# A change to a kernel

A Trainium2 kernel in raw Bass. Each change is traced through the code before it is run; then its result is given, and at the end why.

## The inputs

From the reference program:

~~~python
D_MODEL = 1024
BATCH = 1
SEQ = 256
DEPTH = 1
DEC_BATCH = 8
DEC_SEQ = 1
PAST_LEN = 2048
PAGE_SIZE = 128
CONV_CH = 384
CONV_WIDTH = 31
DIL_GROUPS = ((128, 1), (512, 4), (2048, 16))
DIL_HPG = 4
DIL_HEAD_DIM = 32
DIL_HEADS = 12
DIL_WIDTH = 384
MOBA_HEADS = 4
MOBA_HEAD_DIM = 64
MOBA_WIDTH = 256
MOBA_BLOCK = 256
MOBA_TOP_K = 3
MOBA_Q_CHUNK = 32
FF_HIDDEN = 4 * D_MODEL
N_BRANCH = 3
REL_BUCKETS = 32
REL_MAX_EXACT = 16
REL_MAX_DIST = 2048
N_ATT_HEADS = DIL_HEADS + MOBA_HEADS
NORM_EPS = 1e-6
IN_COLS = 2 * CONV_CH + 3 * DIL_WIDTH + 3 * MOBA_WIDTH + N_BRANCH * D_MODEL
kernel_name = 'gated_parallel_conv_dilated_moba_decoder_step'
F32 = jnp.float32
~~~

The reference program's inputs, by name, type and shape:

~~~text
x_prompt: float32 [1, 256, 1024]
x_sample: float32 [8, 1, 1024]
state_conv: float32 [1, 8, 30, 384]
state_dil_k0: float32 [1, 8, 128, 4, 32]
state_dil_v0: float32 [1, 8, 128, 4, 32]
state_dil_k1: float32 [1, 8, 512, 4, 32]
state_dil_v1: float32 [1, 8, 512, 4, 32]
state_dil_k2: float32 [1, 8, 2048, 4, 32]
state_dil_v2: float32 [1, 8, 2048, 4, 32]
cache_k: float32 [1, 160, 128, 4, 64]
cache_v: float32 [1, 160, 128, 4, 64]
page_table: int32 [8, 16]
rel_bias: float32 [32, 16]
norm_mix_g: float32 [1, 1024]
w_in: float32 [1, 1024, 5760]
b_gate: float32 [1, 3072]
conv_w: float32 [1, 31, 384]
conv_b: float32 [1, 384]
conv_ln_g: float32 [1, 384]
conv_ln_b: float32 [1, 384]
w_conv_out: float32 [1, 384, 1024]
dil_qn_g: float32 [1, 32]
dil_kn_g: float32 [1, 32]
w_dil_out: float32 [1, 128, 1024]
moba_qn_g: float32 [1, 64]
moba_kn_g: float32 [1, 64]
w_moba_out: float32 [1, 256, 1024]
w_out: float32 [1, 1024, 1024]
norm_ffn_g: float32 [1, 1024]
w_ff1: float32 [1, 1024, 4096]
w_ff2: float32 [1, 4096, 1024]
~~~

## The kernel

This version passes the check below. Parts that the changes do not touch are left out, as marked.

~~~python
from contextlib import ExitStack
import concourse.bass as bass
import numpy as np
from concourse import mybir
F32 = mybir.dt.float32
F32R = mybir.dt.float32r
I32 = mybir.dt.int32
U32 = mybir.dt.uint32
ALU = mybir.AluOpType
ACT = mybir.ActivationFunctionType
AX = mybir.AxisListType
P = 128
D = 1024
KD = D // P
SEQ, NS = 256, 8
T = SEQ + NS
C, KC, TAPS = 384, 3, 31
HALO = TAPS - 1
# ... lines 19 to 24 left out
FF = 4 * D
# ... lines 26 to 28 left out
NEG = -1e30
TW = SEQ + P - 1
CHUNK_ORDER = [5, 6, 2, 3, 4, 1, 0] + list(range(7, 15))
UNITS = [3 * c + k for c in CHUNK_ORDER for k in range(3)]
# ... lines 33 to 38 stand in the diff
QK = [0, 1, 2, 3, 6, 7, 8, 9, 10, 11]
BATCHES = [(0, 1), (2, 3), (4, 5, 6), (7, 8, 9)]
BATCH = [b for b, qs in enumerate(BATCHES) for _ in qs]
MEAN_AT = {1.5: 0, 4: 1, 9: 2, 14: 3}
EXPAND_AT = {3: (0, 1), 6: (2, 3), 12: (4, 5), 14: (6,), 17.5: (7, 8), 19.5: (9,)}
OFF, _n = {}, 0
for _k, _w in (("ident", P), ("eps", 1), ("sub8", 1), ("ones", P), ("sum32", DH), ("sum64", DH),
# ... lines 46 to 54 left out
for _k, _w in (("g_mix", KD), ("g_ffn", KD), ("b_gate", 3 * KD), ("conv_w", KC * TAPS), ("conv_b", KC),
# ... lines 56 to 64 left out
def shape_constants():
    c = np.zeros((P, NCONST), np.float32)
    p = np.arange(P)
    def put(name, a):
        lo, hi = OFF[name]
        c[:a.shape[0], lo:hi] = a.reshape(a.shape[0], hi - lo)
    put("ident", np.eye(P))
    put("ones", np.ones((P, P)))
# ... lines 73 to 105 left out
def build_layer(nc, A, O):
# ... lines 107 to 109 left out
    with ExitStack() as ctx:
        place = [0]
        def sb(name, shape, dt=F32, at=None):
            size = int(np.prod(shape[1:])) * 4
            off = place[0] if at is None else at
            t = nc.alloc_sbuf_tensor_at(name, shape, dt, offset=base + off)
            end = -(-(off + size) // 32) * 32
            if at is None:
                place[0] = end
            assert end <= room, (name, end, room)
            return t
        def sem(name):
            return ctx.enter_context(nc.semaphore(name))
        xT = sb("xT", [P, KD, T])
        const = sb("const", [P, NCONST])
        param = sb("param", [P, NPARAM])
        squ = sb("squ", [P, 2, T])
        idle = squ[:, 0, 0:P]
        rx = sb("rx", [P, T])
# ... lines 129 to 132 left out
        acts = [sb(f"acts{k}", [P, KD, T], F32R) for k in range(2)]
        whi = [sb(f"whi{s}", [P, KD, P], F32R) for s in range(WR)]
# ... lines 135 to 148 left out
        el_at = place[0]
# ... lines 150 to 169 left out
        bias = sb("bias", [P, 92])
# ... lines 171 to 195 left out
        t2 = sb("t2", [P, 2, 32])
        nmax = sb("nmax", [P, 16])
        psum_ = sb("psum_", [P, 16])
# ... lines 199 to 205 stand in the diff
        ws = [[sb(f"ws{k}_{s}", [P, KD, P], F32R) for s in range(4)] for k in range(2)]
        rinv = sb("rinv", [P, T])
        rl = sb("rl", [P, 2, T])
# ... lines 209 to 211 left out
        fraw = [sb(f"fraw{s}", [P, 2 * D], at=raw_at + s * 2 * D * 4) for s in range(4)]
        wo_raw = [raw[2], sb("wo1", [P, 3 * D], at=qkv_at), sb("wo2", [P, 2 * D], at=el_at + 2048 * 4)]
        wo_lo = [rawlo[2], sb("wolo1", [P, 3 * D], F32R, at=qkv_at), sb("wolo2", [P, 2 * D], F32R, at=el_at + 2048 * 4)]
        ps = ctx.enter_context(nc.psum_tensor("ps", [P, 8, 512], F32))
        def cst(name, rows=P):
            return const[0:rows, OFF[name][0]:OFF[name][1]]
        def par(name, k=0):
            return param[:, POFF[name][0] + k:POFF[name][0] + k + 1]
        ident, ones = cst("ident"), cst("ones")
        ps_l = ps[:, 4:8, :].rearrange("p a b -> p (a b)")
        first_in, const_in, page_in, hot_in, small_in, state_in = (sem(n) for n in (
            "first_in", "const_in", "page_in", "hot_in", "small_in", "state_in"))
        unit_in = [sem(f"unit_in{u}") for u in range(3)]
        x_in = [sem(f"x_in{t}") for t in range(3)]
        w_in = [sem(f"w_in{s}") for s in range(3)]
        wo_in = [sem(f"wo_in{s}") for s in range(2)]
        kv_in = [sem(f"kv_in{s}") for s in range(3)]
        e_in = [sem(f"e_in{s}") for s in range(2)]
        fw_in = [sem(f"fw_in{s}") for s in range(4)]
        rows_out, sk_in, sv_in = sem("rows_out"), sem("sk_in"), sem("sv_in")
        tab_clear, tab_in = sem("tab_clear"), sem("tab_in")
        stored, conv_stored, copied, y_stored = sem("stored"), sem("conv_stored"), sem("copied"), sem("y_stored")
        x_squared, x_std, x_scaled, h_turned, h_ready = (sem(n) for n in (
            "x_squared", "x_std", "x_scaled", "h_turned", "h_ready"))
        x_turned, x_out_dve, x_out_act, idle_clear = (sem(n) for n in ("x_turned", "x_out_dve", "x_out_act", "idle_clear"))
        rows_made, bias_made, bias_copied = sem("rows_made"), sem("bias_made"), sem("bias_copied")
        idx_ready = sem("idx_ready")
        whi_ready, wlo_ready, hin_hi, m_hi = sem("whi_ready"), sem("wlo_ready"), sem("hin_hi"), sem("m_hi")
        m_sum, inv_ready = sem("m_sum"), sem("inv_ready")
        z_done, z_evac = sem("z_done"), sem("z_evac")
        sq_ready, ms_done, std_done, qn_done = sem("sq_ready"), sem("ms_done"), sem("std_done"), sem("qn_done")
        rstd_done, expanded = sem("rstd_done"), sem("expanded")
        q2_clear, q2_hi, q_split, pick_ready = sem("q2_clear"), sem("q2_hi"), sem("q_split"), sem("pick_ready")
        nat_done, nat_evac = sem("nat_done"), sem("nat_evac")
        qb_done, prod_done, kred_done = sem("qb_done"), sem("prod_done"), sem("kred_done")
        padded, u_ready, conv_done, tap_ready = sem("padded"), sem("u_ready"), sem("conv_done"), sem("tap_ready")
        conv_step = [sem(f"conv_step{c}") for c in range(KC)]
        dve = sem("dve_step")
        new_prod, new_ready, new_dot, new_read = sem("new_prod"), sem("new_ready"), sem("new_dot"), sem("new_read")
        rows_placed, route_ready, route_dot, sel_ready, sel_turned, selT_ready, sel_spread, sel_read = (sem(n) for n in (
            "rows_placed", "route_ready", "route_dot", "sel_ready", "sel_turned", "selT_ready", "sel_spread", "sel_read"))
        mc_ready, mc_turned, dg_ready, max_spread, sub_ready, exp_done, sum_ready, den_dot, den_read = (
            sem(n) for n in ("mc_ready", "mc_turned", "dg_ready", "max_spread", "sub_ready", "exp_done",
                             "sum_ready", "den_dot", "den_read"))
        pvd_done, pvm_done, so_ready = sem("pvd_done"), sem("pvm_done"), sem("so_ready")
        vo_ready, vt_done, vod_ready, vd_turned, smz_clear = (sem(n) for n in (
            "vo_ready", "vt_done", "vod_ready", "vd_turned", "smz_clear"))
        mean_done, xc_ready, csq_ready, var_done, cstd, cy_ready, cyn, csg, cact_ready = (sem(n) for n in (
# ... lines 260 to 266 stand in the diff
        hi_ready, lo_ready, ff_done, bank_free = (sem(n) for n in (
            "hi_ready", "lo_ready", "ff_done", "bank_free"))
        ahi_ready, ra_ready, a_ready = sem("ahi_ready"), sem("ra_ready"), sem("a_ready")
        y_added, y_turned, y_evac = sem("y_added"), sem("y_turned"), sem("y_evac")
# ... lines 271 to 283 left out
        def out_part(k, tiles):
            return tiles[k][:, :].rearrange("p (k n) -> p k n", n=min(C, D - k * C))
        def rawb(c):
            return raw[c % 3][:, :].rearrange("p (k n) -> p k n", n=D)
# ... lines 288 to 302 left out
        PLACE_AT, WARM_EXP_AT, AFFINE_AT = 22, 26, 42.5
        SCORES_AT = {31.5: 0, 33: 1, 38: 2}
        EXP_AT = {32.5: 0, 33.5: 1, 39.5: 2}
# ... lines 306 to 314 stand in the diff
                 41: 15, 43: 16}
        s_d, s_m = DH ** -0.5, ME ** -0.5
        state = [(A[f"state_dil_k{g}"], A[f"state_dil_v{g}"], O[f"dk{g}_s"], O[f"dv{g}_s"]) for g in range(3)]
        def raw_unit(u, low=False):
            if u < NU:
                part = raw3(u // 3, rawlo if low else raw)
            else:
                part = out_part((u - NU) // 3, wo_lo if low else wo_raw)
            return part[:, :, u % 3 * P:(u % 3 + 1) * P]
        def weights1(slot, u):
            return fraw[slot][:, :].rearrange("p (k n) -> p k n", n=2 * P)[:, :, u * P:(u + 1) * P]
        def weights2(slot, u):
            return fraw[slot][:, u * D:(u + 1) * D].rearrange("p (k n) -> p k n", n=P)
# ... lines 328 to 337 left out
        def tap_buffer(k):
            return rx[:, 0:SEQ] if k % 3 == 2 else squ[:, k % 3, 0:SEQ]
# ... lines 340 to 344 left out
        def sections(b):
            n, w = len(HEADS[b]), SUB[b]
            for k in range(2 * n):
                lo = k % n * 4 * w + k // n * 3 * w
                yield k, el[b % 2][:, lo:lo + (w if k >= n else 3 * w)]
        def square(q):
            return rx[:, :] if q % 3 == 2 else squ[:, q % 3]
# ... lines 352 to 362 left out
        def _(sp):
# ... lines 364 to 367 left out
            def load(c):
                if c >= 3:
                    last = c - 3
                    if last < 15:
                        sp.wait_ge(z_done, 3 * last + 3)
                    if c in (BR0, WO0):
                        sp.wait_ge(pvm_done, NS - 1)
                if c == 0:
                    for u in range(3):
                        k = CHUNK_ORDER[0] * C + u * P
                        sp.dma_start(raw_unit(u), w_in_v[:, :, k:k + P]).then_inc(unit_in[u], 16)
# ... lines 379 to 457 left out
            sp.wait_ge(br_done, KD)
            for s in range(4):
                if s == 3:
                    sp.wait_ge(wo_done, 3)
# ... lines 462 to 469 left out
            with sp.Fori(1, 4) as i:
                for s in range(4):
                    sp.wait_ge(lo_ready, i * 8 + 2 * s - 6)
# ... lines 473 to 481 left out
            for s in range(4):
                sp.wait_ge(lo_ready, 32 + 2 * s - 6)
                load_ff(0, s, True)
            copy_state(5)
            def load_and_store(i, copy):
                for s in range(4):
                    sp.wait_ge(lo_ready, i * 8 + 32 + 2 * s - 6)
# ... lines 489 to 503 left out
        def _(pool):
# ... lines 505 to 537 left out
            def low(u):
                pool.wait_ge(whi_ready, u + 1)
                pool.tensor_tensor(raw_unit(u, True), raw_unit(u), whi[u % WR][:, :, :].bitcast(F32), ALU.subtract
                                   ).then_inc(wlo_ready, 1)
            def new_products():
                pool.wait_ge(z_evac, U_B)
                pool.wait_ge(qn_done, len(QK))
                pool.tensor_tensor(pnd[:, :, :], qkv[:, U_DQ:U_DQ + 3, SEQ:T], qkv[:, U_DK:U_DK + 3, SEQ:T], ALU.mult).then_inc(new_prod, 1)
# ... lines 546 to 585 left out
        def _(pe):
# ... lines 587 to 616 left out
            def bias_tables():
# ... lines 618 to 628 left out
                pe.matmul(ps[:, 3, 76:92], ones[0:1, :], tab[0:1, :], start=True, stop=True).then_inc(bias_made, 1)
            def exact(out, u, ready, between=None):
                pe.wait_ge(whi_ready, u + 1)
                for k in range(KD):
                    if ready is not None:
                        pe.wait_ge(ready, k + 1)
                    for a in range(2):
                        pe.matmul(out, whi[u % WR][:, k], acts[a][:, k], start=k + a == 0, stop=False)
                if between is not None:
                    extras(between)
                pe.wait_ge(wlo_ready, u + 1)
                for k in range(KD):
                    ins = pe.matmul(out, raw_unit(u, True)[:, k], acts[0][:, k], start=False, stop=k == KD - 1)
                return ins
            def unit(j):
                if j >= 2:
                    pe.wait_ge(z_evac, j - 1)
                exact(ps[:, j % 2, 0:T], j, None if j else h_ready, j - 0.5).then_inc(z_done, 1)
# ... lines 647 to 667 left out
            def natural(i):
                kind, u, _ = NAT[i]
                bank = 2 + i % 2
# ... lines 671 to 695 left out
            def spread_query(n):
# ... lines 697 to 702 left out
                lo, hi = (384, 640) if n < NS else (0, 384)
                sel = pickq[:, n % NS:n % NS + 1].broadcast_to([2 * DH, P])
                pe.matmul(spread_bank(n), sel, q2[:, lo:hi], start=True, stop=True).then_inc(qb_done, 1)
# ... lines 706 to 713 left out
            def route():
                pe.wait_ge(route_ready, 1)
                pe.wait_ge(new_read, 4)
                pe.matmul(ps[0:32, 3, 384:392], rt[:, :], cst("blk"), start=True, stop=True).then_inc(route_dot, 1)
# ... lines 718 to 720 left out
            def spread_selection():
                pe.wait_ge(selT_ready, 1)
                pe.matmul(ps[:, 3, 424:456], cst("blkT", NB), selT[:, :], start=True, stop=True).then_inc(sel_spread, 1)
# ... lines 724 to 727 left out
            def spread_max():
                pe.wait_ge(dg_ready, 1)
                pe.matmul(ps[:, 3, 384:448], ones[0:64, :], dg[:, :], start=True, stop=True).then_inc(max_spread, 1)
            def denominators():
                pe.wait_ge(sum_ready, 2)
                pe.wait_ge(cstd, 1)
                pe.matmul(ps[:, 2, 0:64], ones, ssum[:, :], start=True, stop=True).then_inc(den_dot, 1)
# ... lines 735 to 771 left out
            def conv_mean():
                pe.wait_ge(conv_done, 1)
                for c in range(KC):
                    pe.wait_ge(conv_step[c], TAPS)
# ... lines 776 to 833 left out
            def branches(i):
                if i == 0:
                    pe.wait_ge(so_ready, 2)
                    pe.wait_ge(o_evac, 2)
# ... lines 838 to 844 stand in the diff
                for t in range(2):
                    pe.matmul(ps[:, b0 + 1, 0:T], rawb(BR1)[:, 1 + t, cols], oT[:, 1 + t], start=t == 0, stop=t == 1)
                if i == 0:
                    pe.wait_ge(cact_ready, 1)
                    pe.wait_ge(w_in[BR0 % 3], arrived[BR0])
                for t in range(KC):
                    ins = pe.matmul(ps[:, b0 + 2, 0:T], rawb(BR0)[:, t, cols], ca[:, t], start=t == 0, stop=t == KC - 1)
                ins.then_inc(br_done, 1)
# ... lines 853 to 864 stand in the diff
            warm(KD - 1, WARM[1])
            for i in range(KD):
                turn_h(i)
                if i in (2, 5):
                    warm(0, WARM[2])
            def extras(at):
# ... lines 871 to 898 left out
                if at in SUM_AT:
                    if SUM_AT[at] == 4:
                        turn_sums(0)
                    values_moba(SUM_AT[at])
                if at == DIL_AT:
                    values_dilated()
                if at == TURN_DIL_AT:
                    turn_dilated()
                if at == TURN_SUM_AT:
                    turn_sums(1)
                if at == MEAN_CONV_AT:
                    conv_mean()
                if at == VAR_CONV_AT:
                    conv_var()
                if at == DEN_AT:
                    denominators()
            for j in range(NU):
                unit(j)
                extras(j)
            for i in range(KD):
                branches(i)
# ... lines 920 to 941 stand in the diff
                    ins = pe.transpose(ps[0:n, 6 + m, t * P:(t + 1) * P], yT[:, m, t * P:t * P + n], ident)
                ins.then_inc(y_turned, 1)
            def second(i, first):
                for u in range(8):
                    m = u // 4
                    pe.wait_ge(lo_ready, i * 8 + u + 33)
# ... lines 948 to 950 left out
                    if first and u < 4:
                        pe.wait_ge(a_ready, k0 + KD + 2)
                    product(4 + m, u % 4, [[as_[b][:, k0 + k] for k in range(KD)] for b in range(2)],
                            u % 4 == 0, u % 4 == 3).then_inc(ff_done, 1)
                    if u == 1 and not first:
# ... lines 956 to 959 left out
            with pe.Fori(1, 4) as i:
# ... lines 961 to 963 left out
        def _(sc):
# ... lines 965 to 967 left out
            sc.activation(ssx[:, 6:7], cst("eps"), ACT.Sqrt)
            for k, t in enumerate((2, 0, 1)):
# ... lines 970 to 973 left out
                sc.activation(ssx[0:n, 3 + t:4 + t], ssx[0:n, t:t + 1], ACT.Sqrt, bias=cst("eps", n), scale=1.0 / D
                              ).then_inc(x_std, 1)
            sc.wait_ge(small_in, 16)
            def tables_out():
                sc.wait_ge(bias_made, 1)
                sc.copy(trow[:, :], ps[0:16, 2, 0:TW]).then_inc(rows_made, 1)
                sc.wait_ge(bias_made, 2)
                sc.copy(bias[:, :], ps[:, 3, 0:92]).then_inc(bias_copied, 2)
            def x_out(b):
                sc.wait_ge(x_turned, b + 2)
                sc.copy(xT[:, 2 * b:2 * b + 2, 0:SEQ], ps[:, b, :].rearrange("p (a c) -> p a c", a=2)
                        ).then_inc(x_out_act, 1)
            def high(u):
# ... lines 987 to 993 left out
                if WR <= u < NU + WR:
                    sc.wait_ge(z_done, u - WR + 1)
                elif u >= NU + WR:
                    sc.wait_ge(wo_done, u - NU - WR + 1)
                sc.copy(whi[u % WR][:, :, :], raw_unit(u)).then_inc(whi_ready, 1)
            x_out(0)
            x_out(1)
            for i in range(KD):
# ... lines 1002 to 1004 left out
                sc.activation(acts[0][:, i], ps[:, H_BANK[i], 0:T], ACT.Copy, scale=par("g_mix", i)).then_inc(hin_hi, 1)
# ... lines 1006 to 1009 left out
            def take(j):
# ... lines 1011 to 1016 left out
                if j in Q_UNITS:
# ... lines 1018 to 1021 left out
                    sc.copy(qkv[:, j, SEQ:T], z[:, SEQ:T]).then_inc(z_evac, 1)
# ... lines 1023 to 1031 left out
                if j < 15:
                    sc.copy(qkv[:, j], z).then_inc(z_evac, 1)
                elif j < U_A:
                    sc.activation(cb[:, j - U_B], z, ACT.Sigmoid).then_inc(z_evac, 1)
                elif j < U_G:
                    sc.copy(ca[:, j - U_A], z).then_inc(z_evac, 1)
                else:
                    sc.activation(gate_tile(j - U_G), z, ACT.Identity, bias=par("b_gate", j - U_G)).then_inc(z_evac, 1)
            def deviation(b):
# ... lines 1041 to 1044 left out
                sc.activation(stdc[0:r, b % 2], ps[0:r, 6, 0:T], ACT.Sqrt, bias=cst("eps", r)).then_inc(std_done, 1)
            def natural_out(i):
                kind, u, col = NAT[i]
                bank = 2 + i % 2
                sc.wait_ge(nat_done, i + 1)
                if i == 0:
                    sc.wait_ge(q2_clear, 1)
                    sc.wait_ge(const_in, 16)
                    sc.copy(pickq[:, :], cst("pickq", 2 * DH)).then_inc(pick_ready, 1)
                if kind == "q":
                    sc.copy(q2[0:NS, col:col + P], ps[0:NS, bank, 256:384]).then_inc(q2_hi, 1)
# ... lines 1056 to 1064 left out
                else:
                    off = {"k": 0, "v": 640, "u": 1280}[kind] + col
                    sc.copy(snat[:, off:off + P], ps[0:NS, bank, 256:384]).then_inc(nat_evac, 1)
            def place_rows():
                sc.wait_ge(qn_done, len(QK))
                sc.copy(ps[:, 7, 0:64], bias[:, 0:64])
                sc.copy(ps[:, 7, 64:64 + KC * TAPS], param[:, POFF["conv_w"][0]:POFF["conv_w"][1]]).then_inc(rows_placed, 1)
# ... lines 1072 to 1079 left out
            def sums_out(g):
# ... lines 1081 to 1083 left out
                sc.copy(vo[:, :], ps[:, 3, 256:512]).then_inc(vo_ready, 1)
            def dilated_out():
                sc.wait_ge(pvd_done, 1)
                sc.copy(vod[:, :], ps[:, 5, 0:256]).then_inc(vod_ready, 1)
# ... lines 1088 to 1090 left out
            def conv_deviation():
                sc.wait_ge(var_done, 1)
                sc.activation(rx[:, :], ps[:, 2, 0:T], ACT.Sqrt, bias=cst("eps"), scale=1.0 / C).then_inc(cstd, 1)
# ... lines 1094 to 1100 left out
            def tap(k):
                w = param[:, POFF["conv_w"][0] + 2 * TAPS + k:POFF["conv_w"][0] + 2 * TAPS + k + 1]
                src = uext[:, 2, k:k + SEQ]
                if k == 0:
                    sc.wait_ge(u_ready, KC + 1)
                    sc.wait_ge(padded, 1)
                    sc.activation(ca[:, 2, 0:SEQ], src, ACT.Identity, bias=par("conv_b", 2), scale=w).then_inc(conv_step[2], 1)
# ... lines 1108 to 1110 left out
                sc.activation(tap_buffer(k), src, ACT.Copy, scale=w).then_inc(tap_ready, 1)
# ... lines 1112 to 1117 left out
            def prompt_scale(b):
                sc.wait_ge(inv_ready, b + 1)
                for k, part in sections(b):
                    at = PARTS[b] + k
                    sc.activation(part, part, ACT.Copy, scale=pinv[:, at:at + 1]).then_inc(p_ready, 1)
            def probs_out(b):
                for k in range(4):
                    sc.wait_ge(pt_done, 4 * b + k + 1)
                    sc.copy(el[b % 2][:, k * 512:(k + 1) * 512], ps[:, 4 + k, :]).then_inc(pt_evac, 1)
            def outputs_out(t):
                sc.wait_ge(o_done, t + 1)
                sc.copy(oT[:, :, t * P:(t + 1) * P], ps[:, 4, 0:3 * P].rearrange("p (a c) -> p a c", c=P)[:, :, ::-1]
                        ).then_inc(o_evac, 1)
            for j in range(NU):
# ... lines 1132 to 1134 left out
                if j + WR < NU:
                    high(j + WR)
                if j + 0.5 in MEAN_AT:
                    deviation(MEAN_AT[j + 0.5])
                for at in (j, j + 0.5):
# ... lines 1140 to 1153 left out
                    if at == WARM_EXP_AT:
                        sc.activation(ssx[:, 7:8], cst("eps"), ACT.Exp)
# ... lines 1156 to 1159 left out
                    if SUM_AT.get(at) in (3, 7):
                        sums_out(SUM_AT[at] // 4)
                    if at == DIL_AT:
                        dilated_out()
                    if at == MEAN_CONV_AT:
                        conv_square()
                    if at == VAR_CONV_AT:
                        conv_deviation()
                    if at == AFFINE_AT:
# ... lines 1169 to 1175 stand in the diff
                if 1 <= i <= WR:
                    high(NU + i - 1)
                if i >= 2:
                    high_merged(i - 2)
            high_merged(KD - 2)
            high_merged(KD - 1)
            def high_ff1(i, u):
                s, n = (u // 2) % 4, u // 8
                sc.wait_ge(fw_in[s], i * 16 + 16 * (n + 1))
                sc.wait_ge(ff_done, i * 8 + u + 1)
                sc.copy(ws[0][u % 4][:, :, :], weights1(s, u % 2)).then_inc(hi_ready, 1)
            def high_ff2(i, u):
                s, n = (u // 2) % 4, u // 8
                sc.wait_ge(fw_in[s], i * 16 + 16 * (n + 5))
                sc.wait_ge(ff_done, i * 8 + u + 33)
                sc.copy(ws[0][u % 4][:, :, :], weights2(s, u % 2)).then_inc(hi_ready, 1)
            sc.wait_ge(m_ready, KD)
            for i in range(KD):
                sc.wait_ge(x1_ready, i + 1)
                sc.activation(hs[0][:, i], xT[:, i], ACT.Copy, scale=par("g_ffn", i)).then_inc(h_hi, 1)
                if i == 0:
                    sc.activation(rx[:, :], xT[:, 0], ACT.Square).then_inc(x1_squared, 1)
                else:
                    if i >= 3:
                        sc.wait_ge(x1_added, i - 2)
                    sc.activation(squ[:, i % 2], xT[:, i], ACT.Square).then_inc(x1_squared, 1)
                if i < KD - WR:
                    high(NU + i + WR)
                if 5 <= i < 7:
# ... lines 1205 to 1213 stand in the diff
                for u in range(8):
                    high_ff1(i, u + 3)
                    hidden(i, u)
            for u in range(8):
# ... lines 1218 to 1222 left out
            def rows_back(i, m):
                sc.wait_ge(y_turned, i * 2 + m + 1)
                sc.copy(ynat[:, bass.ds(i * 6 + m * 3, 2), :], ps[:, 6 + m, 0:256].rearrange("p (t c) -> p t c", t=2))
                sc.copy(ynat[0:NS, bass.ds(i * 6 + m * 3 + 2, 1), :], ps[0:NS, 6 + m:7 + m, 256:384]).then_inc(y_evac, 1)
# ... lines 1227 to 1229 left out
            with sc.Fori(1, 3) as i:
# ... lines 1231 to 1242 left out
        def _(v):
            steps = [0]
            def step(ins):
                steps[0] += 1
                ins.then_inc(dve, 1)
                v.wait_ge(dve, steps[0])
            v.memset(idle, 0.0).then_inc(idle_clear, 1)
            v.wait_ge(x_turned, 1)
            v.tensor_copy(xT[:, :, SEQ:T], ps[:, 4, 0:KD * NS].rearrange("p (i n) -> p i n", n=NS)).then_inc(x_out_dve, 1)
            v.wait_ge(page_in, 16)
            v.wait_ge(first_in, 16)
            v.tensor_scalar(pidx[:, :], ptab[:, :], float(PAGE // ROWS), cst("sub8"), ALU.mult, ALU.add
                            ).then_inc(idx_ready, 1)
            for k, t in enumerate((2, 0, 1)):
# ... lines 1257 to 1259 left out
                v.tensor_scalar(xs[0:n, t], xnat[0:n, t], ssx[0:n, t:t + 1], None, ALU.mult).then_inc(x_scaled, 1)
# ... lines 1261 to 1265 left out
            for i in range(KD):
                v.wait_ge(h_turned, i + 1)
                v.wait_ge(hin_hi, i + 1)
                v.scalar_tensor_tensor(acts[1][:, i], ps[:, H_BANK[i], 0:T], par("g_mix", i), acts[0][:, i].bitcast(F32),
                                       ALU.mult, ALU.subtract).then_inc(h_ready, 1)
# ... lines 1271 to 1282 left out
            def query_low(i):
                _, u, col = NAT[i]
                v.wait_ge(q2_hi, Q_UNITS.index(u) + 1)
                v.tensor_tensor(q2[DH:DH + NS, col:col + P], ps[0:NS, 2 + i % 2, 256:384],
                                q2[0:NS, col:col + P].bitcast(F32), ALU.subtract).then_inc(q_split, 1)
            def score_cache(n):
# ... lines 1289 to 1292 left out
                v.tensor_tensor(k, k, q, ALU.mult).then_inc(prod_done, 1)
# ... lines 1294 to 1297 left out
            def score_state(lo, hi):
# ... lines 1299 to 1304 left out
                if hi == NS:
                    v.wait_ge(prod_done, 2 * NS)
                    v.tensor_reduce(ps[:, 5, 0:96], stk[:, :, :, :].rearrange("p g n (h e) -> p (g n h) e", e=DH), AX.X,
                                    ALU.add).then_inc(kred_done, 1)
            def taps(lo, hi):
                w = param[:, POFF["conv_w"][0]:POFF["conv_w"][1]].rearrange("p (c k) -> p c k", c=KC)
                for k in range(lo, hi):
                    for c in range(2):
                        src, acc = uext[:, c, k:k + SEQ], taps_at(c)
                        if k == 0:
                            v.wait_ge(u_ready, KC + 1)
                            v.wait_ge(padded, 1)
                            v.wait_ge(nat_evac, N_U)
                            v.tensor_scalar(acc, src, w[:, c, 0:1], par("conv_b", c), ALU.mult, ALU.add
                                            ).then_inc(conv_step[c], 1)
                        else:
                            v.wait_ge(conv_step[c], k)
                            v.scalar_tensor_tensor(ca[:, c, 0:SEQ] if k == TAPS - 1 else acc, src, w[:, c, k:k + 1], acc,
                                                   ALU.mult, ALU.add).then_inc(conv_step[c], 1)
            def sample_taps():
                v.wait_ge(nat_evac, N_U)
                v.wait_ge(u_ready, 1)
                v.wait_ge(rows_placed, 1)
                w = ps[:, 7, 64:64 + KC * TAPS].rearrange("p (c k) -> p c k", c=KC)
                for c in range(KC):
                    step(v.tensor_tensor(usx[:, c], usx[:, c], w[:, c:c + 1, :].broadcast_to([P, NS, TAPS]), ALU.mult))
                taken = ps[:, 7, 160:160 + KC * NS].rearrange("p (c n) -> p c n", c=KC)
                step(v.tensor_reduce(taken, usx[:, :, :, :], AX.X, ALU.add))
                b = param[:, POFF["conv_b"][0]:POFF["conv_b"][1]].unsqueeze(2).broadcast_to([P, KC, NS])
                v.tensor_tensor(ca[:, :, SEQ:T], taken, b, ALU.add).then_inc(conv_done, 1)
# ... lines 1335 to 1338 left out
            def new_rows():
                v.wait_ge(new_dot, 1)
                v.wait_ge(bias_copied, 2)
                for g in range(4):
                    cols = slice(g * 32, g * 32 + 32)
                    v.scalar_tensor_tensor(nh(ln[:, cols]), nh(ps[:, 3, 256 + g * 32:288 + g * 32]), s_d if g < NG else s_m,
                                           rows_n(76 + 4 * g, 4), ALU.mult, ALU.add).then_inc(new_read, 1)
            def route_sums():
                v.wait_ge(kred_done, NS)
                v.tensor_reduce(rt[:, :].rearrange("p (n h) -> p n h", h=MH),
                                sm[:, :, :].rearrange("p n (r h) -> p n h r", h=MH), AX.X, ALU.add).then_inc(route_ready, 1)
# ... lines 1350 to 1353 left out
            def state_logits():
                v.wait_ge(kred_done, NS + 1)
                for g in range(NG):
                    cols = slice(g * 32, g * 32 + 32)
                    ins = v.scalar_tensor_tensor(nh(sd[:, cols]), nh(ps[:, 5, cols]), s_d, rows_n(64 + 4 * g, 4),
# ... lines 1359 to 1363 left out
            def select_blocks():
# ... lines 1365 to 1373 left out
                v.tensor_scalar(selb[:, :], some, -NEG, NEG, ALU.mult, ALU.add).then_inc(sel_ready, 1)
# ... lines 1375 to 1377 left out
            def cache_maxima():
# ... lines 1379 to 1381 left out
                v.tensor_tensor(m4, m4, mask, ALU.add).then_inc(sel_read, 1)
# ... lines 1383 to 1385 left out
            def spread_maxima():
# ... lines 1387 to 1389 left out
                v.tensor_tensor(dg[:, :], ident[0:64, 0:64], mm.broadcast_to([64, 64]), ALU.mult).then_inc(dg_ready, 1)
            def subtract_maxima():
# ... lines 1392 to 1397 left out
                v.tensor_tensor(v3, v3, gd, ALU.subtract).then_inc(sub_ready, 1)
                m4 = sm[:, :, :].rearrange("p n (r h) -> p n r h", h=MH)
                gm = nh(top_m[:, 32:64]).unsqueeze(2).broadcast_to([P, NS, ROWS, MH])
                v.tensor_tensor(m4, m4, gm, ALU.subtract).then_inc(sub_ready, 1)
                v3 = ln[:, 0:96].rearrange("p (g m) -> p g m", g=NG)
                v.tensor_tensor(v3, v3, gd, ALU.subtract).then_inc(sub_ready, 1)
                v.tensor_tensor(ln[:, 96:128], ln[:, 96:128], top_m[:, 32:64], ALU.subtract).then_inc(sub_ready, 1)
# ... lines 1405 to 1413 left out
            def sample_denominators():
                v.wait_ge(den_dot, 1)
                v.tensor_tensor(gmx[:, 0:32], ps[:, 2, 0:32], lmax[:, :], ALU.add)
                v.tensor_tensor(gmx[:, 32:64], ps[:, 2, 32:64], ln[:, 96:128], ALU.add).then_inc(den_read, 1)
                v.wait_ge(den_read, 1)
                step(v.reciprocal(rden[:, :], gmx[:, :]))
            def outputs_dilated():
# ... lines 1421 to 1429 left out
                v.tensor_reduce(oT[:, 0, SEQ:T], nh(lmax[:, :]), AX.X, ALU.add).then_inc(so_ready, 1)
            def outputs_moba():
# ... lines 1432 to 1440 left out
                v.tensor_reduce(oT[:, 1:3, SEQ:T], t2v, AX.X, ALU.add).then_inc(so_ready, 1)
            def conv_center():
                v.wait_ge(conv_step[2], TAPS)
# ... lines 1444 to 1452 left out
            def conv_swish():
                v.wait_ge(csg, 1)
                v.tensor_tensor(ca[:, :, :], ca[:, :, :], csq[:, :, :], ALU.mult).then_inc(cact_ready, 1)
# ... lines 1456 to 1505 left out
            new_rows()
            route_sums()
            score_state(0, 1)
# ... lines 1509 to 1519 stand in the diff
            prompt_logits(0)
            taps(1, 6)
            prompt_probs(0)
            prompt_logits(1)
# ... lines 1524 to 1559 stand in the diff
                v.scalar_tensor_tensor(hs[1][:, k], xT[:, k], par("g_ffn", k), hs[0][:, k].bitcast(F32),
                                       ALU.mult, ALU.subtract).then_inc(h_lo, 1)
            def low(i, u, second):
                v.wait_ge(hi_ready, i * 8 + u + 1 + (32 if second else 0))
                s = (u // 2) % 4
                v.tensor_tensor(ws[1][u % 4][:, :, :], (weights2 if second else weights1)(s, u % 2),
# ... lines 1566 to 1572 stand in the diff
                    v.wait_ge(x1_squared, i)
                    if i >= 3:
                        v.wait_ge(x1_added, i - 2)
                    v.tensor_tensor(rx[:, :], rx[:, :], squ[:, (i - 1) % 2], ALU.add).then_inc(x1_added, 1)
                if i == 6:
                    low(0, 0, False)
            low_x1(KD - 1)
# ... lines 1580 to 1592 stand in the diff
                t = i * 8 + u
                v.tensor_copy(as_[0][:, bass.ds(t, 1)], ra[:, u % 2:u % 2 + 1]).then_inc(ahi_ready, 1)
                v.wait_ge(ahi_ready, i * 8 + u + 1)
                v.tensor_tensor(as_[1][:, bass.ds(t, 1)], ra[:, u % 2:u % 2 + 1], as_[0][:, bass.ds(t, 1)].bitcast(F32),
                                ALU.subtract).then_inc(a_ready, 1)
            with v.Fori(0, 3) as i:
# ... lines 1599 to 1604 left out
            def add_residual(i, m):
                v.wait_ge(ff_done, i * 8 + 4 * m + 40)
                v.tensor_tensor(yT[:, m:m + 1], xT[:, bass.ds(i * 2 + m, 1)], ps[:, 4 + m:5 + m, 0:T], ALU.add
                                ).then_inc(y_added, 1)
            with v.Fori(0, 3) as i:
# ... lines 1610 to 1621 left out
_OUTS = [("y_prompt", (1, SEQ, D)), ("y_sample", (NS, 1, D)), ("conv_p", (1, 1, HALO, C)), ("conv_s", (1, NS, HALO, C))] \
# ... lines 1623 to 1625 left out
def kernel(**inputs):
# ... lines 1627 to 1632 left out
    a["param"] = np.concatenate(
        [cols(inputs["norm_mix_g"], KD), cols(inputs["norm_ffn_g"], KD), cols(inputs["b_gate"], 3 * KD),
         np.asarray(inputs["conv_w"])[0].reshape(TAPS, KC, P).transpose(2, 1, 0).reshape(P, KC * TAPS),
# ... lines 1636 to 1649 left out
~~~

## The check

Each version is built for the chip and then run in the instruction-level simulator with its race detector on. The run must end, and the outputs must be finite and agree with the reference within bounds. A version can fail by a data race, a semaphore race, a deadlock, NaN or inf, wrong values, a read of memory that it has not written, or a refusal by the build. The simulator fills memory that was never written with NaN and refuses most reads of bytes that still belong to an earlier tile. The race detector takes semaphore waits and drains, with what follows from them, as order. Queue order serves between TensorE's matmuls and transposes, except in the row-tile case below; on another engine it does not order a compute instruction's write after an earlier compute instruction's read, whatever the distance. It also counts as data races, when nothing orders them, two engines on one PSUM bank and 32-partition quadrant, reads included; two matmuls from different row tiles of one tiling mode into one bank and quadrant; and two Pool instructions in which different Q7 cores both read or both write the same 16 partitions, the cores being counted from each operand's start partition. A wait on an engine's compute instruction covers its earlier compute instructions. Most reads of SBUF or PSUM bytes last written under another tensor's name are refused, padding included.

## Change 1, to the kernel above

~~~diff
--- before.py
+++ after.py
@@ -33,6 +33,7 @@
 WR = 3
 WARM = (10, 4, 1)
 H_BANK = [4, 5, 6, 7, 1, 2, 3, 4]
+FF_BANK = [2, 3, 0, 1]
 U_MQ, U_MK, U_MV, U_DQ, U_DK, U_DV, U_B, U_A, U_G = 0, 2, 4, 6, 9, 12, 15, 18, 21
 NU = len(UNITS)
 Q_UNITS = [0, 1, 6, 7, 8]
@@ -199,7 +200,7 @@
         pinv = sb("pinv", [P, 16])
         xs = sb("xs", [P, 3, D], at=el_at)
         ssx = sb("ssx", [P, 8])
-        mtmp = sb("mtmp", [P, 2, 3, T], at=el_at)
+        mtmp = sb("mtmp", [P, 2, T], at=el_at)
         place[0] = second_half
         hs = [sb(f"hs{k}", [P, KD, T], F32R) for k in range(2)]
         as_ = [sb(f"as{k}", [P, FT, T], F32R) for k in range(2)]
@@ -260,7 +261,7 @@
             "mean_done", "xc_ready", "csq_ready", "var_done", "cstd", "cy_ready", "cyn", "csg", "cact_ready"))
         score_done, l_read, l_ready, p_exp, p_ready, pt_done, pt_evac, o_done, o_evac = (sem(n) for n in (
             "score_done", "l_read", "l_ready", "p_exp", "p_ready", "pt_done", "pt_evac", "o_done", "o_evac"))
-        gate_ready, br_done, br_read, m_ready = sem("gate_ready"), sem("br_done"), sem("br_read"), sem("m_ready")
+        gate_ready, br_done, m_ready = sem("gate_ready"), sem("br_done"), sem("m_ready")
         wo_done, x1_ready, x1_squared, x1_added, x1_summed, x1_std = (sem(n) for n in (
             "wo_done", "x1_ready", "x1_squared", "x1_added", "x1_summed", "x1_std"))
         h_hi, h_lo = sem("h_hi"), sem("h_lo")
@@ -306,9 +307,9 @@
         SCALE_AT = {33: 0, 35: 1, 40: 2}
         TURN_AT = {34.5: 0, 37: 1, 41: 2}
         VALUES_AT = {35.5: 0, 42: 1}
-        SUM_AT = {32.5: 0, 33.5: 1, 35: 2, 36.5: 3, 37.5: 4, 39: 5, 42.5: 6, 43: 7}
-        DIL_AT, TURN_DIL_AT, TURN_SUM_AT = 40.5, 42, 44
-        MEAN_CONV_AT, VAR_CONV_AT, DEN_AT = 39.5, 41.5, 43.5
+        SUM_AT = {32.5: 0, 33.5: 1, 35.5: 2, 36.5: 3, 37.5: 4, 39: 5, 42.5: 6, 43: 7}
+        DIL_AT, TURN_DIL_AT, TURN_SUM_AT = 40.5, 42, 43.5
+        MEAN_CONV_AT, VAR_CONV_AT, DEN_AT = 39.5, 41, 42
         TAP_AT = {23 + k / 2: k for k in range(TAPS)}
         ADD_AT = {26 + k: tuple(x for x in (2 * k, 2 * k + 1) if 0 < x < TAPS) for k in range((TAPS + 1) // 2)}
         KV_AT = {2: 0, 3: 1, 5: 2, 10: 3, 13: 4, 16: 5, 18: 6, 21: 7, 25: 9, 28: 10, 35: 11, 36: 12, 37: 13, 38: 14,
@@ -838,7 +839,7 @@
                     pe.wait_ge(z_evac, NU)
                     pe.wait_ge(w_in[BR1 % 3], arrived[BR1])
                 if i >= 2:
-                    pe.wait_ge(br_read, i - 1)
+                    pe.wait_ge(m_sum, i - 1)
                 b0 = 3 * (i % 2)
                 cols = slice(i * P, (i + 1) * P)
                 pe.matmul(ps[:, b0, 0:T], rawb(BR1)[:, 0, cols], oT[:, 0], start=True, stop=True)
@@ -853,12 +854,27 @@
             def project_out(i):
                 if i >= 2:
                     pe.wait_ge(x1_ready, i - 1)
-                exact(ps[:, 6 + i % 2, 0:T], NU + i, None if i else m_ready).then_inc(wo_done, 1)
+                if i:
+                    exact(ps[:, 7 - i % 2, 0:T], NU + i, None).then_inc(wo_done, 1)
+                    return
+                out, hi, lo = ps[:, 7, 0:T], whi[NU % WR], raw_unit(NU, True)
+                pe.wait_ge(whi_ready, NU + 1)
+                for k in range(KD - 1):
+                    pe.wait_ge(m_ready, k + 1)
+                    for a in range(2):
+                        pe.matmul(out, hi[:, k], acts[a][:, k], start=k + a == 0, stop=False)
+                pe.wait_ge(wlo_ready, NU + 1)
+                for k in range(KD - 1):
+                    pe.matmul(out, lo[:, k], acts[0][:, k], start=False, stop=False)
+                pe.wait_ge(m_ready, KD)
+                for a in range(2):
+                    pe.matmul(out, hi[:, KD - 1], acts[a][:, KD - 1], start=False, stop=False)
+                pe.matmul(out, lo[:, KD - 1], acts[0][:, KD - 1], start=False, stop=True).then_inc(wo_done, 1)
             def sum_x1():
                 pe.wait_ge(x1_added, KD - 2)
-                pe.matmul(ps[:, 0, 0:T], ones, rx[:, :], start=True, stop=False)
+                pe.matmul(ps[:, 6, 0:T], ones, rx[:, :], start=True, stop=False)
                 pe.wait_ge(x1_squared, KD)
-                pe.matmul(ps[:, 0, 0:T], ones, squ[:, (KD - 1) % 2], start=False, stop=True).then_inc(x1_summed, 1)
+                pe.matmul(ps[:, 6, 0:T], ones, squ[:, (KD - 1) % 2], start=False, stop=True).then_inc(x1_summed, 1)
             pe.wait_ge(idle_clear, 1)
             warm(KD - 1, WARM[0])
             turn_x()
@@ -920,22 +936,28 @@
             pe.sem_inc(ff_done, 4)
             for i in range(KD):
                 project_out(i)
-            sum_x1()
-            def product(bank, s, rhs, first, last):
+            def product(bank, s, rhs, first, last, each=False):
                 for k in range(KD):
+                    if each:
+                        pe.wait_ge(h_hi, k + 1)
+                        pe.wait_ge(h_lo, k + 1)
                     for a, b in ((0, 0), (0, 1), (1, 0)):
                         ins = pe.matmul(ps[:, bank, 0:T], ws[a][s][:, k], rhs[b][k],
                                         start=first and k == 0 and (a, b) == (0, 0),
                                         stop=last and k == KD - 1 and (a, b) == (1, 0))
                 return ins
-            pe.wait_ge(h_hi, KD)
-            pe.wait_ge(h_lo, KD)
-            with pe.Fori(0, 4) as i:
+            halves = [[hs[b][:, k] for k in range(KD)] for b in range(2)]
+            for u in range(8):
+                pe.wait_ge(lo_ready, u + 1)
+                pe.wait_ge(bank_free, u + 1)
+                product(FF_BANK[u % 4], u % 4, halves, True, True, u == 0).then_inc(ff_done, 1)
+                if u == 0:
+                    sum_x1()
+            with pe.Fori(1, 4) as i:
                 for u in range(8):
                     pe.wait_ge(lo_ready, i * 8 + u + 1)
                     pe.wait_ge(bank_free, i * 8 + u + 1)
-                    product(2 + u % 2, u % 4, [[hs[b][:, k] for k in range(KD)] for b in range(2)],
-                            True, True).then_inc(ff_done, 1)
+                    product(FF_BANK[u % 4], u % 4, halves, True, True).then_inc(ff_done, 1)
             def turn_output(i, m):
                 pe.wait_ge(y_added, i * 2 + m + 3)
                 for t, n in ((0, P), (1, P), (2, NS)):
@@ -1169,7 +1191,7 @@
                         conv_affine()
             def high_merged(i):
                 sc.wait_ge(m_sum, i + 1)
-                sc.copy(acts[0][:, i], mtmp[:, i % 2, 0]).then_inc(m_hi, 1)
+                sc.copy(acts[0][:, i], ps[:, 6, 0:T]).then_inc(m_hi, 1)
             gv = gates[:, :, :].rearrange("p (b i) t -> p b i t", b=3)
             for i in range(KD):
                 sc.activation(gv[:, :, i], gv[:, :, i], ACT.Sigmoid).then_inc(gate_ready, 1)
@@ -1205,9 +1227,9 @@
                     high_ff1(0, i - 5)
             high_ff1(0, 2)
             sc.wait_ge(x1_summed, 1)
-            sc.activation(rx[:, :], ps[:, 0, 0:T], ACT.Sqrt, bias=cst("eps"), scale=1.0 / D).then_inc(x1_std, 1)
+            sc.activation(rx[:, :], ps[:, 6, 0:T], ACT.Sqrt, bias=cst("eps"), scale=1.0 / D).then_inc(x1_std, 1)
             def hidden(i, u):
-                sc.wait_ge(bank_free, i * 8 + u + 3)
+                sc.wait_ge(bank_free, i * 8 + u + 5)
                 sc.wait_ge(a_ready, i * 8 + u + 1)
                 sc.activation(ra[:, u % 2], rl[:, u % 2], ACT.Square).then_inc(ra_ready, 1)
             with sc.Fori(0, 3) as i:
@@ -1509,11 +1531,11 @@
             select_blocks()
             score_state(1, 3)
             selection_row()
+            sample_taps()
             cache_maxima()
             score_state(3, 6)
             score_state(6, NS)
             state_logits()
-            sample_taps()
             spread_maxima()
             taps(0, 1)
             subtract_maxima()
@@ -1524,36 +1546,32 @@
             sample_sums()
             taps(6, 8)
             prompt_probs(1)
-            taps(8, 28)
+            taps(8, TAPS)
             prompt_logits(2)
-            taps(28, TAPS)
             prompt_probs(2)
             conv_center()
             conv_scale()
             sample_denominators()
             outputs_dilated()
+            conv_swish()
             outputs_moba()
-            conv_swish()
+            def low_merged(i):
+                v.wait_ge(m_hi, i + 1)
+                v.tensor_tensor(acts[1][:, i], ps[:, 6, 0:T], acts[0][:, i].bitcast(F32), ALU.subtract
+                                ).then_inc(m_ready, 1)
             def merge(i):
                 v.wait_ge(br_done, i + 1)
                 v.wait_ge(gate_ready, i + 1)
-                if i >= 2:
-                    v.wait_ge(m_ready, i - 1)
                 b0 = 3 * (i % 2)
                 g = gates[:, :, :].rearrange("p (b i) t -> p b i t", b=3)[:, :, i]
-                mt = mtmp[:, i % 2]
-                v.tensor_tensor(mt, ps[:, b0:b0 + 3, 0:T], g, ALU.mult).then_inc(br_read, 1)
-                v.wait_ge(br_read, i + 1)
-                step(v.tensor_tensor(mt[:, 0], mt[:, 0], mt[:, 1], ALU.add))
-                v.tensor_tensor(mt[:, 0], mt[:, 0], mt[:, 2], ALU.add).then_inc(m_sum, 1)
-            def low_merged(i):
-                v.wait_ge(m_hi, i + 1)
-                v.tensor_tensor(acts[1][:, i], mtmp[:, i % 2, 0], acts[0][:, i].bitcast(F32), ALU.subtract
-                                ).then_inc(m_ready, 1)
+                br, mt = ps[:, b0:b0 + 3, 0:T], mtmp[:, i % 2]
+                step(v.tensor_tensor(br, br, g, ALU.mult))
+                step(v.tensor_tensor(mt, br[:, 0], br[:, 1], ALU.add))
+                if i:
+                    low_merged(i - 1)
+                v.tensor_tensor(ps[:, 6, 0:T], mt, br[:, 2], ALU.add).then_inc(m_sum, 1)
             for i in range(KD):
                 merge(i)
-                if i:
-                    low_merged(i - 1)
             low_merged(KD - 1)
             def low_x1(k):
                 v.wait_ge(h_hi, k + 1)
@@ -1566,7 +1584,7 @@
                                 ws[0][u % 4][:, :, :].bitcast(F32), ALU.subtract).then_inc(lo_ready, 1)
             for i in range(KD):
                 v.wait_ge(wo_done, i + 1)
-                v.tensor_tensor(xT[:, i], xT[:, i], ps[:, 6 + i % 2, 0:T], ALU.add).then_inc(x1_ready, 1)
+                v.tensor_tensor(xT[:, i], xT[:, i], ps[:, 7 - i % 2, 0:T], ALU.add).then_inc(x1_ready, 1)
                 if i:
                     low_x1(i - 1)
                 if i >= 2:
@@ -1580,13 +1598,13 @@
             low(0, 1, False)
             v.sem_inc(a_ready, 2)
             v.sem_inc(y_added, 2)
-            v.sem_inc(bank_free, 2)
+            v.sem_inc(bank_free, 4)
             v.wait_ge(x1_std, 1)
             step(v.reciprocal(rinv[:, :], rx[:, :]))
             low(0, 2, False)
             def hidden_split(i, u, ahead):
                 v.wait_ge(ff_done, i * 8 + u + 5)
-                v.scalar_tensor_tensor(rl[:, u % 2], ps[:, 2 + u % 2, 0:T], 0.0, rinv[:, :], ALU.max, ALU.mult
+                v.scalar_tensor_tensor(rl[:, u % 2], ps[:, FF_BANK[u % 4], 0:T], 0.0, rinv[:, :], ALU.max, ALU.mult
                                        ).then_inc(bank_free, 1)
                 low(*ahead)
                 v.wait_ge(ra_ready, i * 8 + u + 1)
~~~

### Trace

1. Hunks in order.
 - FF_BANK = [2, 3, 0, 1] is added.
 - mtmp shrinks to [P, 2, T].
 - br_read is dropped.
 - SUM_AT, TURN_SUM_AT, VAR_CONV_AT and DEN_AT move.
 - branches waits on m_sum.
 - project_out uses bank 7 - i % 2, with a new order for i = 0.
 - sum_x1 uses bank 6.
 - The first pass of ff1 is unrolled, with waits per k on h_hi and h_lo; sum_x1 follows product 0.
 - high_merged reads ps bank 6.
 - The x1 deviation reads bank 6.
 - hidden waits for bank_free + 5.
 - Vector: sample_taps moves up, taps(8, TAPS) runs whole, and conv_swish comes before outputs_moba.
 - merge works in place in PSUM and writes bank 6; low_merged moves inside merge.
 - x1 reads bank 7 - i % 2; bank_free is seeded with 4; hidden_split reads FF_BANK.

2. FF banks. Are the four banks counted correctly? `v.sem_inc(bank_free, 4)` and the wait `bank_free, u + 1` let products 0 to 3 start. Product 4 needs 5, which is hidden_split 0 done on bank 2. Product 31 needs 32, which is split 27 on the same bank 1. hidden waits i*8+u+5, which is split u itself. hidden_split waits ff_done i*8+u+5 with a seed of 4, so product u. The counts agree.

3. First ff1 product. Can it form a cycle with sum_x1? Product 0 needs lo_ready 1 (`low(0, 0, False)` at i == 6), bank_free 1 (seeded after low(0, 1)), and all of h_hi and h_lo. The printed lines put none of these behind x1_std. Then sum_x1 gives x1_summed, the scalar engine gives x1_std, and the vector engine goes on. low(0, 1) needs high_ff1(0, 1), whose ff_done wait of 2 is met by `pe.sem_inc(ff_done, 4)`. No cycle is seen.

4. Bank 6 in sum_x1. project_out(7) writes bank 7 - 1 = 6, and the vector engine reads it at i = 7. The sixth x1_added increment comes at i = 7, after that read on the same engine, and a wait covers an engine's earlier instructions. `pe.wait_ge(x1_added, KD - 2)` closes it.

5. project_out. For i = 0 the sum has all 24 products: hi by both acts for k = 0..6, lo for k = 0..6, then three for k = 7. Start is set only on k = a = 0 and stop only on the last. `pe.wait_ge(m_ready, KD)` stands before anything of project_out(1) touches bank 6, so every merge access to bank 6 has finished by then. For i >= 2 the wait x1_ready i-1 frees the bank of i-2. This order holds.

6. branches against merge. For i = 2, b0 = 0 and the wait is m_sum 1. The m_sum increment of merge(0) is on its last read of br, so banks 0 to 2 are free. For i = 7 the wait is m_sum 6, from merge(5), which used banks 3 to 5. The removed br_read wait is replaced soundly on the TensorE side.

7. merge, by hand.
 - i = 0: `step(v.tensor_tensor(br, br, g, ALU.mult))` waits for itself, then `step(v.tensor_tensor(mt, br[:, 0], br[:, 1], ALU.add))`, then the write of ps[:, 6, 0:T] with m_sum 1.
 - The scalar engine waits for m_sum 1, copies bank 6 into acts[0][:, 0] and raises m_hi to 1.
 - i = 1: multiply, add into mt slot 1, each with a wait. Then low_merged(0) waits for m_hi 1 and reads ps[:, 6, 0:T] into acts[1][:, 0] with m_ready 1. The next instruction is `v.tensor_tensor(ps[:, 6, 0:T], mt, br[:, 2], ALU.add)`.

8. Is bank 6 safe against the scalar reader? The write of merge(1) follows the m_hi 1 wait in low_merged(0), so the scalar copy of bank 6 has finished. The next scalar copy needs m_sum 2. Scalar and vector are ordered on that bank.

9. Is bank 6 safe against the vector engine's own read? low_merged(0) reads the 264 columns, and the following instruction writes the same 264 columns. The only wait between merge's step and that write is m_hi, which comes before the read. The read raises m_ready, yet the vector engine waits for no m_ready here. The old merge had `v.wait_ge(m_ready, i - 1)` before rewriting its slot; that wait went with the two-slot mtmp, and bank 6 has one slot only. The check states that queue order on an engine other than TensorE does not order a write after an earlier read. The Trainium skill's VectorE page says that the drain between operations is not a data-visibility fence. The write is therefore unordered with the read: a data race at i = 1, repeated for i = 2..7. No other semaphore closes it, since the scalar side's m_hi 1 depends only on m_sum 1.

10. mt slots. mt slot 0 is read by the last add of merge(0) and rewritten in merge(2). The steps of merge(1) come after that read, and their waits cover earlier instructions, so this reuse is ordered.

11. Operands of the first add. br[:, 0] and br[:, 1] are both tensor inputs in PSUM. The Trainium skill's PSUM page says that a VectorE instruction may take at most one tensor input from PSUM, and that a second reads as zeros with no error reported. The middle branch would then drop out of the merge, giving wrong values on the chip. Whether the builder refuses such an operand is not shown. The printed lines that pass use one PSUM tensor each, for example `usx` against `w` in sample_taps. This is a second fault, whichever way it would surface.

12. Moved schedule entries. sample_taps needs nat_evac, u_ready and rows_placed, and still runs before taps(0, 1). conv_swish before outputs_moba only needs csg. denominators at 42 waits for sum_ready 2 and cstd, and VAR_CONV_AT at 41 comes before it. What conv_var and turn_sums write is left out, so nothing is concluded on those positions.

13. Weighing. The race on bank 6 is certain on every schedule by the check's own rule, and its lines are all printed. The double PSUM input could make the build refuse first, or make values wrong, but its treatment by the builder is unknown and the chip itself raises nothing. The forecast is a data race on ps[:, 6, 0:T] between low_merged(0)'s read and merge(1)'s final write, with a refused operand as the nearest alternative.

Verdict before the run: it fails with a data race (chance of passing: 5 in 100).

### Result

The version was refused by the build.

~~~text
AssertionError: tensor_tensor: in0 and in1 cannot both be in PSUM; an instruction reads at most one non-scalar input from PSUM (copy one to SBUF first)
  line 1665, in kernel: build_layer(nc, A, O)
  line 1264, in build_layer: @block.vector
  line 1574, in _: merge(i)
  line 1569, in merge: step(v.tensor_tensor(mt, br[:, 0], br[:, 1], ALU.add))
~~~

## Trying a fix

Step 11 found it: line 1569 gives `br[:, 0]` and `br[:, 1]` as in0 and in1, both in PSUM, and `merge(i)` was refused. One must come from SBUF; `mt` is free for it. Step 9's unordered rewrite of bank 6 needs a `m_ready` wait too.

~~~diff
--- before.py
+++ after.py
@@ -1566,8 +1566,10 @@
                 g = gates[:, :, :].rearrange("p (b i) t -> p b i t", b=3)[:, :, i]
                 br, mt = ps[:, b0:b0 + 3, 0:T], mtmp[:, i % 2]
-                step(v.tensor_tensor(br, br, g, ALU.mult))
-                step(v.tensor_tensor(mt, br[:, 0], br[:, 1], ALU.add))
+                step(v.tensor_tensor(mt, br[:, 0], g[:, 0], ALU.mult))
+                step(v.tensor_tensor(br[:, 1:3], br[:, 1:3], g[:, 1:3], ALU.mult))
+                step(v.tensor_tensor(mt, mt, br[:, 1], ALU.add))
                 if i:
                     low_merged(i - 1)
+                    v.wait_ge(m_ready, i)
                 v.tensor_tensor(ps[:, 6, 0:T], mt, br[:, 2], ALU.add).then_inc(m_sum, 1)
             for i in range(KD):
~~~

Each instruction in `merge` now has one PSUM input and one SBUF input. The steps order the products before the adds, and `m_ready` at i orders low_merged(i - 1)'s read before bank 6 is rewritten. That wait cannot block, as its increment precedes it on the same engine. The remaining risk is a fault the refusal hid: a bank clash from the moved schedule entries, whose bodies are partly left out. Chance of passing: 72 in 100.

The patched version passed the check.

The run confirms that the patched version builds and ends without a race report, though it was not run on a chip. The patch cures the refusal. The `m_ready` wait went in with it and no run tested it alone, so the race of step 9 rests on the check's rule. The `step` on the first product is one wait more than needed, since the second `step` covers it. One of the three products now goes to SBUF; the other two stay in PSUM.

## Why change 1 failed

The rule that decides the case is that a VectorE instruction takes at most one tensor input from PSUM, which the Trainium skill's PSUM page states and the builder asserts. Before the change the products went into `mtmp` in SBUF, so both adds found their inputs there. The change's in-place multiply left the products in PSUM, and the next add took two of them.

On a chip. The build refuses this version, so no program exists and nothing reaches a chip.

The trace in hindsight. Step 11 found the cause and then weakened it: "Whether the builder refuses such an operand is not shown." The check lists a refusal by the build among the ways to fail, and the cited page allows one PSUM tensor input. A build refusal precedes any simulation, so it ranks above the race, which step 13 put first.

Step 9's race was never reached by the failing version. By the check's rule on a write after an earlier read it stands, as no printed wait between the read in `low_merged(0)` and the last add of `merge(1)` covers that read. The patched version adds `v.wait_ge(m_ready, i)` there. Its pass agrees with that reading but does not prove it, since no run left the wait out.

Step 9 also leans on the VectorE page's drain warning, which concerns a read after a write; the check's own sentence carries the point. Its "the two-slot mtmp" did not go either: the change keeps two slots, as `[P, 2, T]`, and what lost its second slot is the merged sum, now in bank 6.

To carry over. When a change leaves intermediate results in PSUM instead of SBUF, look at every later VectorE instruction that reads one of them and count its PSUM tensor inputs, pointer scalars and the `MATCH_VALUE_LOAD` pairs that the PSUM page exempts aside; more than one is refused at build, ahead of any race the simulator might report.
